# A change to a kernel

A Trainium2 kernel in raw Bass. Each change is traced through the code before it is run; then its result is given, and at the end why.

## The inputs

From the reference program:

~~~python
D_MODEL = 1024
BATCH = 1
SEQ = 256
DEPTH = 1
HEAD_DIM = 128
DSA_HEADS = 4
MOBA_HEADS = 4
IDX_HEADS = 8
IDX_DIM = 64
DSA_TOPK_MAX = 256
MOBA_BLOCK = 256
MOBA_TOPK = 3
D_FF = -(-8 * D_MODEL // 768) * 256
ROPE_THETA = 10000.0
EPS = 1e-6
NEG = -1e30
DSA_Q_BLOCK = 128
MOBA_Q_BLOCK = 32
DSA_W = DSA_HEADS * HEAD_DIM
MOBA_W = MOBA_HEADS * HEAD_DIM
IN_SIZES = (DSA_W, DSA_W, DSA_W, IDX_HEADS * IDX_DIM, IDX_DIM, IDX_HEADS,
            MOBA_W, MOBA_W, MOBA_W, D_MODEL, D_MODEL)
IN_W = sum(IN_SIZES)
N_MOD = 6
DEPTH_2 = 2
N_A_LAYERS = DEPTH_2 // 2
N_B_LAYERS = DEPTH_2 - N_A_LAYERS
D_FF_2 = 2816
CONV_WIDTH = 3
N_HEADS = 16
HEAD_DIM_2 = D_MODEL // N_HEADS
N_KV_GROUPS = 4
HEADS_PER_GROUP = N_HEADS // N_KV_GROUPS
CMP_BLOCK = 32
CMP_STRIDE = 16
CMP_HIDDEN = 4 * HEAD_DIM_2
SEL_BLOCK = 64
N_SELECT = 16
WINDOW = 512
N_BRANCH = 3
N_KV_SLOTS = 6
QUERY_CHUNK = 32
FORCE_SCORE = 1e9
MASK_SCORE = -1e30
_drawn_inputs = setup_inputs
def setup_inputs(seed=0):
    out = dict(first_inputs(seed))
    for name, value in second_inputs(seed + 1).items():
        if name != "x":
            out[name + "_2"] = value
    return out
def setup_inputs(seed=0):
    import zlib
    import numpy as np
    out = dict(_drawn_inputs(seed))
    spreads = {}
    factors = {'g_mix_norm': 3.996,
     'g_ffn_norm': 2.802,
     'g_q_dsa': 8.0,
     'g_k_dsa': 8.0,
     'g_q_moba': 8.0,
     'g_k_moba': 8.0,
     'ffn_norm_2': 4.331,
     'kv_norm_2': 8.0,
     'cmp_pos_2': 3.219,
     'cmp_b1_2': 61.434,
     'k_norm_2': 8.0,
     'q_norm_2': 8.0}
    for name, (base, spread) in spreads.items():
        noise = np.random.default_rng([zlib.crc32(name.encode()), seed]).standard_normal(out[name].shape)
        drawn = base * np.exp(spread * noise) if base else spread * noise
        out[name] = __import__('jax').numpy.asarray(drawn.astype(out[name].dtype))
    for name, factor in factors.items():
        out[name] = (out[name] * factor).astype(out[name].dtype)
    return out
~~~

## The kernel

This version passes the check below. Parts that the changes do not touch are left out, as marked.

~~~python
from contextlib import ExitStack
import numpy as np
import concourse.bass as bass
from concourse import mybir
ALU = mybir.AluOpType
ACT = mybir.ActivationFunctionType
F32 = mybir.dt.float32
F32R = mybir.dt.float32r
BF16 = mybir.dt.bfloat16
AX = mybir.AxisListType
P = 128
T = 256
TT = T // P
D = 1024
KT = D // P
FF = 2816
GC = 256
NJ = FF // GC
UNIT = 2048
RING = 3
EARLY = 6
HD = 128
# ... lines 23 to 25 left out
NQ, DH, NG = 16, 64, 4
CB, CS = 32, 16
NC = (T - CB) // CS + 1
# ... lines 29 to 33 left out
C_COSI, C_SINI, C_MASK, C_CM, C_CV, C_END = 768, 896, 1024, 1280, 1312, 1344
# ... lines 35 to 42 left out
        for tt in range(TT):
# ... lines 44 to 49 left out
    for tt in range(TT):
# ... lines 51 to 57 left out
def make_plan():
    plan, units = [], []
    def add(kind, **a):
        item = dict(a, kind=kind)
        plan.append(item)
        return item
    def lin(stage, chunk, parts, before_evac=()):
        for part in range(parts):
            add("lin", stage=stage, chunk=chunk, part=part, parts=parts, unit=len(units))
            units.append((stage, chunk, part))
        plan.extend(before_evac)
# ... lines 69 to 81 stand in the diff
        add("nq", pair=0)
        add("nmax", pair=0)
        for i in range(pairs + 4):
            if i < pairs:
# ... lines 86 to 105 left out
    def norm(n, plain):
        if plain:
            plan.extend(tgroup("norm", 4, norm=n))
            add("square")
        else:
            add("square")
            add("scale_x", norm=n)
            plan.extend(tgroup("normf", 4, norm=n))
# ... lines 114 to 125 left out
    def part(stage, chunk, number, parts, after=(), inside=()):
        subs = len(inside) if inside else 1
        for q in range(subs):
            add("lin", stage=stage, chunk=chunk, part=number, parts=parts, unit=len(units), sub=q, subs=subs)
            if inside:
                plan.extend(inside[q])
        units.append((stage, chunk, number))
        for a in after:
            plan.extend(a)
        add("then split", unit=len(units) - 1)
    def evac(stage, chunk=0):
        return [dict(kind="evac", stage=stage, chunk=chunk)]
# ... lines 138 to 173 left out
    inside = spread(steps, 4)
# ... lines 175 to 185 left out
    inside = spread(steps, 4)
# ... lines 187 to 196 left out
    part("bb", 1, 0, 1, [evac("bb", 0), mod_sum(11)])
    plan.extend(evac("bb", 1))
    add("mod_a", norm=1)
    plan.extend(tgroup("merged", 4))
# ... lines 201 to 213 stand in the diff
    part("cb", 1, 0, 2, [evac("cb", 0), conv[2]])
# ... lines 215 to 226 stand in the diff
    ffn(3, "f3", 6)
    add("xp", s=0)
    part("cm", 0, 0, 2)
# ... lines 230 to 235 left out
    plan.append(dict(kind="tp", stage="hc", g=0, c=1))
    add("cmp", s=1)
    plan.append(dict(kind="tp", stage="kc", g=0))
    norm(7, True)
    lin("qg", 0, 2)
    lin("gn", 0, 1)
# ... lines 242 to 251 stand in the diff
        while s <= upto and s < len(units):
            full.append(dict(kind="split", unit=s))
            s += 1
    for item in plan:
# ... lines 256 to 269 left out
    count = {}
    def number(key, n=1):
        count[key] = count.get(key, 0) + n
        return count[key] - n
    raw = []
    unit_raw, pair_after, pi_of = {}, {}, {}
    last_p = None
    for item in full:
# ... lines 278 to 282 left out
        if k == "mod":
            item["raw"] = len(raw)
            raw.append(("mod", item["m"], item["half"]))
        if k == "lin" and item["part"] == 0 and item.get("sub", 0) == 0:
            pi_of[item["stage"], item["chunk"]] = item["pi"] = number("pi")
# ... lines 288 to 295 stand in the diff
                item["rope"] = number("rope")
            if st in ("qb", "kb", "qa", "ka", "qg") or (st == "kv" and item["chunk"]):
                item["nq"] = number("nq")
# ... lines 299 to 310 left out
        if k == "ffn":
            item["tg"], item["hl"], item["gi"] = number("tg", NJ), number("hl", NJ), number("gi", NJ)
            for u in range(item["have"], min(item["unit"] + 3 * NJ + RING, len(units))):
                unit_raw[u] = len(raw)
# ... lines 315 to 321 stand in the diff
    find, made = {}, {}
    for item in full:
        k, st = item["kind"], item.get("stage")
# ... lines 325 to 335 left out
        if k == "lin":
            find["pi", st, item["chunk"]] = item["pi"]
            find["unit", st, item["chunk"]] = item["unit"]
        if k == "glu":
# ... lines 340 to 346 stand in the diff
    return full, units, raw, unit_raw, find, pair_after, freed
def turn(r):
    return (r - EARLY) // RING + 1
PAIRED = ("norm", "normf", "o", "merged")
def two_block_program(nc, A, out):
    plan, units, raws, unit_raw, find, pair_after, freed = make_plan()
# ... lines 353 to 358 left out
    plain = dict(ba=A["w_br_dsa"][0], bb=A["w_br_moba"][0], out1=A["w_out"][0], co=A["conv_w_out_2"][0],
                 kv=A["kv_w_2"], wo=A["nsa_w_o_2"][0])
    def unit_source(u):
        stage, c, part = units[u]
        ks = slice(4 * part, 4 * part + 4)
        if stage in in_at:
            if stage == "ki":
                return w_in[:, :, in_at["ki"]:in_at["ki"] + ID + IH], KT * (ID + IH)
            at = in_at[stage] + 512 * c
            return w_in[:, ks, at:at + 512], UNIT
        if stage in plain:
# ... lines 370 to 385 left out
    with ExitStack() as ctx:
# ... lines 387 to 389 left out
        def sem(name):
            if name not in sems:
                sems[name] = ctx.enter_context(nc.semaphore(name))
            return sems[name]
        raw = sb("raw_ring", [RING, UNIT])
        w_hi = sb("w_hi_ring", [RING, UNIT], F32R)
        w_lo = sb("w_lo_ring", [RING, UNIT], F32R)
        h_hi = sb("h_hi", [KT, T], F32R)
        h_lo = sb("h_lo", [KT, T], F32R)
        f_hi = sb("f_hi", [2, 2, T], F32R)
        f_lo = sb("f_lo", [2, 2, T], F32R)
# ... lines 401 to 404 left out
        glu_s = sb("glu_s", [TT, GC])
        glu_a = sb("glu_a", [TT, GC])
# ... lines 407 to 413 left out
        rstd = sb("rstd", [TT])
        qss = sb("qss", [TT, 8])
        qr = sb("qr", [TT, 8])
        half = sb("half", [16])
# ... lines 418 to 426 left out
        arena = sb("arena", [arena_size])
# ... lines 428 to 510 left out
        bank = [ctx.enter_context(nc.psum_tensor(f"bank{b}", [P, 512], F32)) for b in range(8)]
# ... lines 512 to 515 left out
        def wait_group(eng, tg):
            eng.wait_ge(sem(f"t_free{tg % 2}"), tg // 2 + 1)
# ... lines 518 to 522 left out
        def wait_product(eng, stage, chunk):
            eng.wait_ge(sem("unit_used"), find["unit", stage, chunk] + 1)
# ... lines 525 to 550 left out
        def _(sp):
# ... lines 552 to 569 left out
            while r < len(raws):
# ... lines 571 to 578 left out
                                sp.wait_ge(sem("raw_done"), raws[rr - RING][1] + 1 + i * 6)
# ... lines 580 to 588 left out
                if r < EARLY:
# ... lines 590 to 592 left out
                    if r == 2:
                        r1 = [A["g_mix_norm"], A["g_ffn_norm"], A["ffn_norm_2"], A["mix_norm_2"], A["kv_norm_2"], A["conv_w_2"], A["cmp_pos_2"]]
                        at = 0
# ... lines 596 to 613 left out
                sp.wait_ge(sem("x_ready"), 4 * 8)
# ... lines 615 to 617 left out
        def _(pool):
# ... lines 619 to 631 left out
            for item in plan:
# ... lines 633 to 646 left out
                if k == "evac" and item["stage"] == "qg":
                    pool.wait_ge(sem("qss_ready"), item["nq"] + 1)
                    c = item["chunk"]
                    inverse_root(rqn[:, :, 8 * c:8 * c + 8], qss[:, :, :], DH, -DH ** -0.5, "qr_ready")
                if k == "cmp" and item["s"] == 0:
                    pool.wait_ge(sem("qss_ready"), item["nq"] + 1)
                    inverse_root(qr[0:60, 0, 0:1], qss[0:60, 0, 0:1], DH, 1.0, "qr_ready")
                if k == "lin" and item["stage"] == "kv" and item["chunk"] == 0 and item["part"] == 0:
                    pool.wait_ge(sem("x_ready"), 4 * xu[5])
                    pool.dma_start(kgb[:, 0:3, :], A["k_norm_2"].rearrange("(o a) b -> o a b", o=1).to_broadcast([P, 3, DH])).then_inc(sem("small_full"), 16)
                    pool.dma_start(kgb[:, 3, :], A["q_norm_2"].to_broadcast([P, DH])).then_inc(sem("small_full"), 16)
                    pool.dma_start(w2, A["cmp_w2_2"].rearrange("s (k p) d -> p s k d", p=P)).then_inc(sem("small_full"), 16)
                    pool.dma_start(b1r[0:1], A["cmp_b1_2"].rearrange("(o s) n -> o s n", o=1)).then_inc(sem("small_full"), 16)
                    pool.memset(v_bd, 0.0)
                    pool.memset(pc, 0.0)
                    pool.memset(hc_p, 0.0).then_inc(sem("zeros_ready"), 1)
# ... lines 663 to 668 stand in the diff
                if gate is not None:
                    act.wait_ge(sem("unit_used"), gate)
                words = unit_size(u)
                act.activation(w_hi[:, u % RING, 0:words], raw[:, r % RING, 0:words], ACT.Copy)\
                   .then_inc(sem("hi_ready"), 1)
            for item in plan:
                k = item["kind"]
                if k == "init":
# ... lines 677 to 681 left out
                    act.dma_start(b_row[0:1, :], A["b_mod"][0:1, 2 * D:3 * D]).then_inc(sem("b_row_full"), 16)
# ... lines 683 to 686 left out
                if k == "square":
# ... lines 688 to 691 left out
                        act.wait_ge(sem("x_ready"), 4 * xu[n])
                        act.wait_ge(sem("rstd_ready"), n)
# ... lines 694 to 699 stand in the diff
                    if st in PAIRED or st in ("qi", "qb", "kb", "qa", "ka", "ki", "kvt", "qn", "hc", "kc", "pc", "mrow") or \
                            (st == "p" and item["it"] % 2 == 0) or (st == "pn" and item["c"] % 2 == 0):
                        act.wait_ge(sem("t_done"), tg + 1)
                    free = sem(f"t_free{tg % 2}")
                    if st == "norm":
                        col = {2: 16, 3: 48, 4: 24, 5: 64, 6: 32, 7: 56, 8: 40}[item["norm"]]
                        for kk in range(2):
                            ins = act.activation(h_hi[:, 2 * g + kk, :], b[:, kk * T:(kk + 1) * T], ACT.Copy,
                                                 scale=cols1[:, col + 2 * g + kk:col + 2 * g + kk + 1])
                        ins.then_inc(sem("hi_t"), 1)
                    elif st == "normf":
# ... lines 711 to 713 left out
                        for kk in range(2):
                            c = 2 * g + kk
                            ins = act.activation(hf[:, kk, T * (g % 2):T * (g % 2) + T], b[:, kk * T:(kk + 1) * T], ACT.Identity,
                                                 scale=mod_s[:, n, c:c + 1], bias=modc[:, n, c:c + 1])
                        ins.then_inc(sem("hi_t"), 1)
                    elif st in ("o", "merged"):
                        kt = 2 * g
                        act.activation(h_hi[:, kt:kt + 2, :].rearrange("p a b -> p (a b)"), b[:, :], ACT.Copy)\
                           .then_inc(sem("hi_t"), 1)
                    elif st in ("qb", "kb", "qa", "ka"):
                        dst = (q_t if st[0] == "q" else k_t)[:, 2 * g:2 * g + 2, :].rearrange("p a b -> p (a b)")
                        act.activation(dst, b[:, :], ACT.Copy).then_inc(free, 1)
                    elif st == "mrow":
                        if item["of"] >= 2:
                            act.wait_ge(sem("t_done"), find["sum of", item["of"] - 2] + 1)
                        act.activation(acc[:, item["of"] % 2, :], b[:, :], ACT.Copy).then_inc(free, 1)
# ... lines 730 to 830 left out
                            act.wait_ge(sem("t_done"), find["tg", "qn", (0, 1)] + 1)
# ... lines 832 to 847 left out
                        act.wait_ge(sem("t_done"), find["tg", "p", it - 2] + 1)
# ... lines 849 to 862 left out
                if k == "nexp":
                    step, half_ = divmod(item["pair"], 2)
# ... lines 865 to 868 left out
                        act.wait_ge(sem("t_done"), find["tg", "step", step - 2] + 1)
                    for j in (2 * half_, 2 * half_ + 1):
                        for br in range(2):
                            h, c = 4 * g + j, 16 + 8 * step + 2 * j + br
                            ins = act.activation(p_n[:, step % 2, 2 * j + br, 0:n], bank[j][:, br * n:br * n + n], ACT.Exp,
                                                 scale=rqp[:, qt, h:h + 1], bias=mn[:, c:c + 1], accum_out=sm[:, c:c + 1])
# ... lines 875 to 881 left out
                if k == "xp":
                    act.wait_ge(sem("xp_full"), item["s"] + 1)
                    act.activation(xp_hi[:, :, :].rearrange("p a b -> p (a b)"), xpf.rearrange("p a b -> p (a b)"),
                                   ACT.Copy).then_inc(sem("xp_hi_ready"), 1)
                if k == "glu":
                    if item["j"] == 0:
                        act.wait_ge(sem("rstd_ready"), 4)
                    act.wait_ge(sem("unit_used"), item["unit"] + 2)
                    for tt in range(TT):
                        act.activation(glu_s[:, tt, :], bank[tt][:, 0:GC], ACT.Copy, scale=rstd[:, tt:tt + 1])\
                           .then_inc(sem("sg_ready"), 1)
                    act.wait_ge(sem("t_done"), item["tg"] + 1)
                    act.activation(v_t[:, 2 * item["j"]:2 * item["j"] + 2, 2:2 + T],
                                   bank[6 + item["tg"] % 2][:, :].rearrange("p (a t) -> p a t", a=2), ACT.Copy)\
                       .then_inc(sem(f"t_free{item['tg'] % 2}"), 1)
                if k == "ffn":
                    f = item["f"]
                    if f:
                        act.wait_ge(sem("rstd_ready"), item["norm"] + 1)
                    def step(jb, i=None):
                        two = lambda a: 0 if i is None else a * 2 * i
                        def next_split(q):
                            u = item["unit"] + (2 + 3 * (jb - 1) if jb else 0) + q + RING
                            if u >= len(units) or u < item["have"]:
                                return
                            split_at(u)
                        def split_at(u):
                            act.wait_ge(sem(f"raw_full{unit_raw[u] % RING}"), 32 * turn(unit_raw[u]) + two(32))
                            act.wait_ge(sem("unit_used"), u - RING + 1 + two(3))
# ... lines 911 to 948 stand in the diff
                dve.tensor_tensor(w_lo[:, u % RING, 0:words], raw[:, r % RING, 0:words],
                                  w_hi[:, u % RING, 0:words].bitcast(F32), ALU.subtract).then_inc(sem("raw_done"), 1)
            def rope(dst, src, cos, sin, heads, w, done=None):
# ... lines 952 to 961 left out
                tick.step(ins) if done is None else ins.then_inc(sem(done), 1)
            def update(tt, nb, src, how):
                xv = x[:, tt, 512 * nb:512 * nb + 512]
                if how == "half":
                    ins = dve.scalar_tensor_tensor(xv, src, 0.5, xv, ALU.mult, ALU.add)
                elif how == "one":
                    ins = dve.tensor_tensor(xv, src, xv, ALU.add)
                else:
                    g = gt[:, how, 512 * nb:512 * nb + 512]
                    tmp = rope_a if updates[0] % 2 else rope_b
                    if updates[0] >= 2:
                        dve.wait_ge(sem("x_ready"), updates[0] - 1)
                    tick.step(dve.tensor_tensor(tmp, src, g, ALU.mult))
                    ins = dve.tensor_tensor(xv, tmp, xv, ALU.add)
                ins.then_inc(sem("x_ready"), 1)
                updates[0] += 1
            for item in plan:
# ... lines 979 to 1005 left out
                        dve.wait_ge(sem("t_done"), tg + 1)
# ... lines 1007 to 1015 left out
                        dve.wait_ge(sem("hi_t"), item["hl"] + 1)
# ... lines 1017 to 1034 left out
                        dve.wait_ge(sem("t_done"), tg + 1)
# ... lines 1036 to 1043 left out
                        dve.wait_ge(sem("t_done"), tg + 1)
                        dve.tensor_copy(pt_s[:, item["it"] % 2, 0:n], b[:, 0:n]).then_inc(free, 1)
                    if st == "pn" and item["c"] % 2:
                        dve.wait_ge(sem("t_done"), tg + 1)
# ... lines 1048 to 1050 left out
                if k == "conv":
                    wait_group(dve, find["glu tg"])
                    wait_group(dve, find["glu tg"] - 1)
                    dve.wait_ge(sem("v_t_ready"), 1)
                    for kt in (2 * item["g"], 2 * item["g"] + 1):
                        cw = [cols1[:, 72 + 8 * w + kt:73 + 8 * w + kt] for w in range(3)]
                        cv = cv_t[:, kt, :]
# ... lines 1058 to 1060 left out
                if k == "evac":
                    st, c, pi = item["stage"], item["chunk"], item["pi"]
                    b = [bank[2 * (pi % 2) + tt] for tt in range(TT)]
                    free = sem(f"pair_free{pi % 2}")
                    if st in ("ba", "bb"):
# ... lines 1066 to 1069 left out
                        for tt in range(TT):
# ... lines 1071 to 1075 left out
                            else:
                                tick.step(dve.tensor_tensor(v, b[tt][:, :], v, ALU.mult))
                                ins = dve.tensor_tensor(sig[:, tt, 0, 512 * c:512 * c + 512],
# ... lines 1079 to 1086 stand in the diff
                        if item["nq"] == 0:
                            dve.wait_ge(sem("gains_full"), 16 * 4)
                            dve.wait_ge(sem("tables_full"), 16)
# ... lines 1090 to 1103 left out
                        dve.wait_ge(sem("t_done"), find["tg", before, 1] + 1)
# ... lines 1105 to 1130 left out
                            dve.wait_ge(sem("small_full"), 16 * 4)
# ... lines 1132 to 1138 left out
                            dve.wait_ge(sem("t_done"), find["tg", "kvt", (1, 1)] + 1)
# ... lines 1140 to 1161 left out
                        dve.scalar_tensor_tensor(sc, rl[:, hh, 0:n], wi[:, item["tt"], h:h + 1], prev, ALU.mult, ALU.add)\
# ... lines 1163 to 1190 left out
                    dve.tensor_scalar(o1[:, tt, at:at + HD], bank[6 + find["tg", "p", it] % 2][:, T:T + HD], rc[:, it:it + 1], None, ALU.mult)\
# ... lines 1192 to 1251 left out
                        dve.wait_ge(sem("t_done"), find["tg", "pc", (0, 0)] + 1)
# ... lines 1253 to 1298 left out
                if k == "glu":
                    gi = item["gi"]
                    if item["j"] == 0:
                        dve.memset(v_t[:, :, 0:2], 0.0).then_inc(sem("v_t_ready"), 1)
                    for tt in range(TT):
                        dve.wait_ge(sem("sg_ready"), 2 * gi + tt + 1)
                        dve.scalar_tensor_tensor(glu_a[:, tt, :], bank[tt][:, GC:2 * GC], rstd[:, tt:tt + 1], glu_s[:, tt, :],
                                                 ALU.mult, ALU.mult).then_inc(sem("act_ready"), 1)
                if k == "ffn":
                    f = item["f"]
                    def step(jb, i=None):
                        two = lambda a: 0 if i is None else a * 2 * i
                        def next_lo(q):
                            u = item["unit"] + (2 + 3 * (jb - 1) if jb else 0) + q + RING
# ... lines 1313 to 1367 stand in the diff
                    wv = [r_[:, u % RING, 512 * kk:512 * kk + 512] for r_ in (w_hi, w_lo)]
                    for tt in range(TT):
# ... lines 1370 to 1375 stand in the diff
                for tt in range(TT):
                    pe.wait_ge(sem("act_ready"), 2 * gi + tt + 1 + two(2))
                    for kk in range(2):
                        ins = pe.transpose(bank[6 + tg % 2][:, kk * T + tt * P:kk * T + (tt + 1) * P],
                                           glu_a[:, tt, kk * P:(kk + 1) * P], ident)
                ins.then_inc(sem("t_done"), 1)
            for item in plan:
# ... lines 1383 to 1390 left out
                if k == "lin":
                    st, c, part, u, pi = item["stage"], item["chunk"], item["part"], item["unit"], item["pi"]
                    sub, subs = item.get("sub", 0), item.get("subs", 1)
                    pe.wait_ge(sem("raw_done"), u + 1)
                    b = [bank[2 * (pi % 2) + tt] for tt in range(TT)]
                    if part == 0 and sub == 0:
                        if item["pair_before"]:
                            pe.wait_ge(sem(f"pair_free{pi % 2}"), item["pair_before"])
                        if st == "wo":
                            pe.wait_ge(sem("nexp_done"), 2 * len(NSA_STEPS))
                    if st == "cm":
                        pe.wait_ge(sem("xp_ready"), c + 1)
                        if part == 0:
                            pe.wait_ge(sem("small_full"), 16 * 4)
# ... lines 1405 to 1409 left out
                        ins.then_inc(sem("unit_used"), 1)
                        continue
                    n = {"ki": 72, "gn": 48}.get(st, 512)
                    k0 = {"ba": 0, "bb": 4}.get(st, 4 * part)
# ... lines 1414 to 1433 stand in the diff
                    wait_bank(pe, tg)
                    if "outputs" in item:
                        pe.wait_ge(sem("o_ready"), item["outputs"])
# ... lines 1437 to 1461 left out
                    elif st in ("norm", "normf", "o", "merged"):
                        if st == "norm":
                            pe.wait_ge(sem("x_ready"), 4 * xu[item["norm"]] - (2 if g < 2 else 0))
# ... lines 1465 to 1475 left out
                        for kk in range(2):
                            for tt in range(TT):
                                at = (2 * g + kk) * P
                                ins = pe.transpose(b[:, kk * T + tt * P:kk * T + (tt + 1) * P], src[:, tt, at:at + P], ident)
                    elif st in ("qb", "kb", "qa", "ka", "qi"):
                        pe.wait_ge(sem("rope_done"), ("qi", "qb", "kb", "qa", "ka").index(st) + 1)
                        for kk in range(2):
                            for tt in range(TT):
                                at = (2 * g + kk) * P
# ... lines 1485 to 1489 left out
                    elif st == "cb":
                        wait_pair(pe, find["pi", "cb", g // 2])
                        for kk in range(2):
                            for tt in range(TT):
                                at = (2 * g + kk) * P
# ... lines 1495 to 1533 left out
                    ins.then_inc(sem("t_done"), 1)
# ... lines 1535 to 1597 left out
                if k == "nq":
                    step, half_ = divmod(item["pair"], 2)
# ... lines 1600 to 1612 left out
                if k == "nv":
# ... lines 1614 to 1624 left out
                    for n_, (br, kt) in enumerate(units_):
                        wait_group(pe, last - len(units_) + 1 + n_)
                        pt = pt_n[:, (unit0 + n_) % 8, :].rearrange("p (m e q) -> p m e q", m=2, e=2)
                        for e in range(2):
                            pe.matmul(b[64 * e:64 * e + 64, 0:T].rearrange("p (m q) -> p m q", m=2), vn_s[:, br, kt, DH * g:DH * g + DH],
                                      pt[:, :, e, :], start=n_ == 0, stop=False)
# ... lines 1631 to 1641 stand in the diff
                    f = item["f"]
# ... lines 1643 to 1676 stand in the diff
                        step(j)
# ... lines 1678 to 1685 stand in the diff
        "cmp_b1_2", "cmp_w2_2", "k_norm_2", "nsa_w_qg_2", "q_norm_2", "nsa_w_o_2"]
def kernel(**inputs):
# ... lines 1688 to 1698 left out
    args["const"] = nc.dram_tensor("const_dram", (P, C_END), F32, kind="ExternalInput").ap()
# ... lines 1700 to 1703 left out
~~~

## The check

Each version is built for the chip and then run in the instruction-level simulator with its race detector on. The run must end, and the outputs must be finite and agree with the reference within bounds. A version can fail by a data race, a semaphore race, a deadlock, NaN or inf, wrong values, a read of memory that it has not written, or a refusal by the build. The simulator fills memory that was never written with NaN and refuses most reads of bytes that still belong to an earlier tile.

## Change 1, to the kernel above

~~~diff
--- before.py
+++ after.py
@@ -69,13 +69,38 @@
         add("evac", stage=stage, chunk=chunk)
     def tgroup(stage, n, **a):
         return [dict(a, kind="tp", stage=stage, g=g) for g in range(n)]
-    def ffn(f, stage, norm):
-        add("ffn", f=f, stage=stage, norm=norm, unit=len(units))
+    def ffn(f, stage, norm, then=None, begun=False):
+        body = add("ffn", f=f, stage=stage, norm=norm, unit=len(units) - (2 if begun else 0), begun=begun)
         for j in range(NJ + 1):
-            if j < NJ:
+            if j < NJ and not (begun and j == 0):
                 units.extend([(stage, j, 0), (stage, j, 1)])
             if j > 0:
                 units.append((stage + "_d", j - 1, 0))
+        for q in range(4):
+            if q == 3 and then:
+                plan.extend(tgroup("norm", 2, norm=then))
+            add("dn", of=body, q=q)
+    def norm_rest(n):
+        plan.extend(tgroup("norm", 4, norm=n)[2:])
+        add("square")
+    def begin_glu(stage, norm):
+        u = len(units)
+        units.extend([(stage, 0, 0), (stage, 0, 1)])
+        add("gu", unit=u, sub=0)
+        norm_rest(norm)
+        add("gu", unit=u, sub=1)
+    def lin_out(stage, then):
+        lin(stage, 0, 2)
+        add("lin", stage=stage, chunk=1, part=0, parts=2, unit=len(units))
+        units.append((stage, 1, 0))
+        u = len(units)
+        units.append((stage, 1, 1))
+        add("lin", stage=stage, chunk=1, part=1, parts=2, unit=u, sub=0, subs=2, by_tt=True)
+        add("evac", stage=stage, chunk=1, tt=0)
+        plan.extend(tgroup("norm", 2, norm=then))
+        add("lin", stage=stage, chunk=1, part=1, parts=2, unit=u, sub=1, subs=2, by_tt=True)
+        add("evac", stage=stage, chunk=1, tt=1)
+        add("then split", unit=u)
     def nsa_attention():
         pairs, unit = 2 * len(NSA_STEPS), 0
         add("nsa")
@@ -201,13 +226,14 @@
     for c in range(2):
         lin("out1", c, 2)
     norm(1, False)
-    ffn(0, "f0", 1)
-    norm(2, True)
-    ffn(1, "f1", 2)
-    norm(3, True)
+    ffn(0, "f0", 1, then=2)
+    begin_glu("f1", 2)
+    ffn(1, "f1", 2, then=3, begun=True)
+    begin_glu("cv", 3)
     for j in range(4):
-        add("glu", j=j, unit=len(units))
-        units.extend([("cv", j, 0), ("cv", j, 1)])
+        add("glu", j=j, unit=len(units) - (0 if j else 2))
+        if j:
+            units.extend([("cv", j, 0), ("cv", j, 1)])
     conv = [[dict(kind="conv", g=g)] for g in range(4)]
     part("cb", 0, 0, 2, [conv[0]])
     part("cb", 0, 1, 2, [conv[1]])
@@ -215,12 +241,13 @@
     part("cb", 1, 1, 2, [conv[3]])
     plan.extend(evac("cb", 1))
     plan.extend(tgroup("cb", 4))
-    for c in range(2):
-        lin("co", c, 2)
-    norm(4, True)
-    ffn(2, "f2", 4)
-    norm(5, True)
-    for c in range(3):
+    lin_out("co", 4)
+    begin_glu("f2", 4)
+    ffn(2, "f2", 4, then=5, begun=True)
+    part("kv", 0, 0, 2, inside=[tgroup("norm", 4, norm=5)[2:] + [dict(kind="square")], []])
+    part("kv", 0, 1, 2)
+    plan.extend(evac("kv", 0))
+    for c in range(1, 3):
         lin("kv", c, 2, before_evac=[dict(kind="tp", stage="kvt", g=g, c=c - 1) for g in range([0, 4, 2][c])])
     norm(6, True)
     plan.extend([dict(kind="tp", stage="kvt", g=g, c=2) for g in range(2)])
@@ -242,10 +269,9 @@
     lin("qg", 1, 2, before_evac=tgroup("qn", 2, c=0))
     plan.extend(tgroup("qn", 2, c=1))
     nsa_attention()
-    for c in range(2):
-        lin("wo", c, 2)
-    norm(8, True)
-    ffn(4, "f4", 8)
+    lin_out("wo", 8)
+    begin_glu("f4", 8)
+    ffn(4, "f4", 8, begun=True)
     full, s = [], 0
     def split(upto):
         nonlocal s
@@ -288,8 +314,12 @@
             item["pair_before"] = count.get(f"pair{item['pi'] % 2}", 0)
         elif k in ("lin", "evac"):
             item["pi"] = pi_of[item["stage"], item["chunk"]]
+        if k == "lin" and item.get("by_tt") and item["sub"] == 0:
+            item["half"] = number("half")
         if k == "evac":
             st = item["stage"]
+            if item.get("tt") == 0:
+                item["half"] = count["half"] - 1
             if st not in ("out1", "co", "wo"):
                 pair_after[item["pi"]] = number(f"pair{item['pi'] % 2}") + 1
             if st in ("qi", "qb", "kb", "qa", "ka"):
@@ -315,7 +345,7 @@
                 raw.append(("unit", u))
         if k == "glu":
             item["tg"], item["gi"] = number("tg"), number("gi")
-        if k in ("ffn", "glu", "nsa"):
+        if k in ("gu", "ffn", "glu", "nsa"):
             item["pairs_before"] = [count.get(f"pair{q}", 0) for q in range(2)]
         if k in ("qk", "sm", "pv") or (k == "tp" and item["stage"] == "p"):
             item["it"] = number("it " + k)
@@ -340,7 +370,7 @@
             find["glu tg"] = item["tg"]
         if k == "mod":
             find["raw", item["m"], item["half"]] = item["raw"]
-        if k in ("lin", "ffn", "glu"):
+        if k in ("lin", "gu", "ffn", "glu"):
             item["need"] = made
     freed = [("raw_done", r[1] + 1) if r[0] == "unit" else
              ("mod_used", find["of", r[1]] + 1) if r[2] == 0 else ("t_done", find["tg", "mrow", r[1]] + 1) for r in raw]
@@ -663,6 +693,7 @@
         @block.scalar
         def _(act):
             tick = Tick(act, "act_tick")
+            after_norm = []
             act.dma_start(x[:, :, :], A["x"][0].rearrange("(t p) d -> p t d", p=P)).then_inc(sem("x_full"), 16)
             def split(u, r, gate):
                 act.wait_ge(sem(f"raw_full{r % RING}"), 32 * turn(r))
@@ -694,6 +725,9 @@
                     for tt in range(TT):
                         ins = act.activation(junk[:, :], x[:, tt, :], ACT.Square, accum_out=ss[:, tt:tt + 1])
                         tick.step(ins) if tt < TT - 1 else ins.then_inc(sem("ss_ready"), 1)
+                if k in ("square", "xp") and after_norm:
+                    u = after_norm.pop()
+                    split(u, unit_raw[u], u - RING + 1)
                 if k == "tp":
                     st, tg, g = item["stage"], item["tg"], item["g"]
                     b = bank[6 + tg % 2]
@@ -911,38 +945,34 @@
                             act.activation(w_hi[:, u % RING, :], raw[:, unit_raw[u] % RING, :], ACT.Copy)\
                                .then_inc(sem("hi_ready"), 1)
                         qs = [0, 1, 2] if jb else [0, 1]
-                        if jb < NJ:
-                            next_split(0)
-                            act.wait_ge(sem("unit_used"), item["unit"] + 3 * jb + (1 if jb else 2) + two(3))
-                            for tt in range(TT):
-                                act.activation(glu_s[:, tt, :], bank[tt][:, 0:GC], ACT.Silu,
-                                               scale=rstd[:, tt:tt + 1] if f else 1.0).then_inc(sem("sg_ready"), 1)
-                            if jb < NJ - 1:
-                                for q in qs[1:]:
-                                    next_split(q)
-                            tg = item["tg"] + jb
-                            act.wait_ge(sem("t_done"), tg + 1 + two(1))
-                            act.activation(f_hi[:, jb % 2, :, :].rearrange("p a b -> p (a b)"), bank[6 + tg % 2][:, :],
-                                           ACT.Copy).then_inc(sem("hi_t"), 1)
-                            if jb == NJ - 1:
-                                for q in qs[1:]:
-                                    next_split(q)
-                        else:
-                            u = item["unit"] + 3 * NJ - 1 + RING
-                            if u < len(units):
-                                split_at(u)
+                        next_split(0)
+                        act.wait_ge(sem("unit_used"), item["unit"] + 3 * jb + (1 if jb else 2) + two(3))
+                        for tt in range(TT):
+                            act.activation(glu_s[:, tt, :], bank[tt][:, 0:GC], ACT.Silu,
+                                           scale=rstd[:, tt:tt + 1] if f else 1.0).then_inc(sem("sg_ready"), 1)
+                        for q in qs[1:] if jb < NJ - 1 else [1]:
+                            next_split(q)
+                        tg = item["tg"] + jb
+                        act.wait_ge(sem("t_done"), tg + 1 + two(1))
+                        act.activation(f_hi[:, jb % 2, :, :].rearrange("p a b -> p (a b)"), bank[6 + tg % 2][:, :],
+                                       ACT.Copy).then_inc(sem("hi_t"), 1)
+                        if jb == NJ - 1:
+                            next_split(2)
                     first, turns = ffn_loop()
                     for j in range(first):
                         step(j)
                     with act.Fori(0, turns) as i:
                         for h in range(2):
                             step(first + h, i)
-                    for j in range(first + 2 * turns, NJ + 1):
+                    for j in range(first + 2 * turns, NJ):
                         step(j)
+                    u = item["unit"] + 3 * NJ - 1 + RING
+                    if u < len(units):
+                        after_norm.append(u)
         @block.vector
         def _(dve):
             tick = Tick(dve, "dve_tick")
-            updates, after_norm = [0], []
+            updates, after_norm, after_update = [0], [], []
             def lo_split(u, r, two=lambda a: 0):
                 dve.wait_ge(sem("hi_ready"), u + 1 + two(3))
                 words = unit_size(u)
@@ -1079,8 +1109,11 @@
                                                         sig[:, tt, 0, 512 * c:512 * c + 512], v, ALU.add)
                                 ins.then_inc(free, 1) if tt else tick(ins)
                     elif st in ("out1", "co", "wo"):
-                        wait_product(dve, st, c)
-                        for tt in range(TT):
+                        for tt in range(TT) if "tt" not in item else [item["tt"]]:
+                            if item.get("tt") == 0:
+                                dve.wait_ge(sem("half_done"), item["half"] + 1)
+                            else:
+                                wait_product(dve, st, c)
                             update(tt, c, b[tt][:, :], 0 if st == "out1" else "one")
                     elif st in ("qb", "kb", "qa", "ka"):
                         gi = ("qa", "ka", "qb", "kb").index(st)
@@ -1313,55 +1346,54 @@
                             if u >= len(units) or u < item["have"]:
                                 return
                             lo_split(u, unit_raw[u], two)
-                        if jb < NJ:
-                            next_lo(0)
-                            for tt in range(TT):
-                                dve.wait_ge(sem("sg_ready"), 2 * (item["gi"] + jb) + tt + 1 + two(2))
-                                dve.scalar_tensor_tensor(glu_a[:, tt, :], bank[tt][:, GC:2 * GC], rstd[:, tt:tt + 1] if f else 1.0,
-                                                         glu_s[:, tt, :], ALU.mult, ALU.mult).then_inc(sem("act_ready"), 1)
-                            if jb < NJ - 1:
-                                for q in ([1, 2] if jb else [1]):
-                                    next_lo(q)
-                            tg = item["tg"] + jb
-                            dve.wait_ge(sem("hi_t"), item["hl"] + jb + 1 + two(1))
-                            dve.tensor_tensor(f_lo[:, jb % 2, :, :].rearrange("p a b -> p (a b)"), bank[6 + tg % 2][:, :],
-                                              f_hi[:, jb % 2, :, :].rearrange("p a b -> p (a b)").bitcast(F32), ALU.subtract)\
-                               .then_inc(sem(f"t_free{tg % 2}"), 1)
-                            if jb == NJ - 1:
-                                for q in (1, 2):
-                                    next_lo(q)
-                        else:
-                            for nb in range(2):
-                                for tt in range(TT):
-                                    if 2 * nb + tt < 3:
-                                        dve.wait_ge(sem("d_done"), 3 * f + 2 * nb + tt + 1)
-                                    else:
-                                        dve.wait_ge(sem("unit_used"), item["unit"] + 3 * NJ)
-                                    update(tt, nb, bank[2 + 2 * tt + nb][:, :], "half" if f else 1)
+                        next_lo(0)
+                        for tt in range(TT):
+                            dve.wait_ge(sem("sg_ready"), 2 * (item["gi"] + jb) + tt + 1 + two(2))
+                            dve.scalar_tensor_tensor(glu_a[:, tt, :], bank[tt][:, GC:2 * GC], rstd[:, tt:tt + 1] if f else 1.0,
+                                                     glu_s[:, tt, :], ALU.mult, ALU.mult).then_inc(sem("act_ready"), 1)
+                        for q in [1, 2] if 0 < jb < NJ - 1 else [1]:
+                            next_lo(q)
+                        tg = item["tg"] + jb
+                        dve.wait_ge(sem("hi_t"), item["hl"] + jb + 1 + two(1))
+                        dve.tensor_tensor(f_lo[:, jb % 2, :, :].rearrange("p a b -> p (a b)"), bank[6 + tg % 2][:, :],
+                                          f_hi[:, jb % 2, :, :].rearrange("p a b -> p (a b)").bitcast(F32), ALU.subtract)\
+                           .then_inc(sem(f"t_free{tg % 2}"), 1)
                     first, turns = ffn_loop()
                     for j in range(first):
                         step(j)
                     with dve.Fori(0, turns) as i:
                         for h in range(2):
                             step(first + h, i)
-                    for j in range(first + 2 * turns, NJ + 1):
+                    for j in range(first + 2 * turns, NJ):
                         step(j)
                     u = item["unit"] + 3 * NJ - 1 + RING
                     if u < len(units):
+                        after_update.append(u - 1)
                         after_norm.append(u)
+                if k == "dn":
+                    body, q = item["of"], item["q"]
+                    nb, tt = divmod(q, 2)
+                    if q < 3:
+                        dve.wait_ge(sem("d_done"), 3 * body["f"] + q + 1)
+                    else:
+                        dve.wait_ge(sem("unit_used"), body["unit"] + 3 * NJ)
+                    update(tt, nb, bank[2 + 2 * tt + nb][:, :], "half" if body["f"] else 1)
+                    if q == 3 and after_update:
+                        u = after_update.pop()
+                        lo_split(u, unit_raw[u])
         @block.tensor
         def _(pe):
-            def free_pairs(item):
-                for q, n in enumerate(item["pairs_before"]):
-                    if n:
-                        pe.wait_ge(sem(f"pair_free{q}"), n)
+            def free_pairs(item, pairs=(0, 1)):
+                for q in pairs:
+                    if item["pairs_before"][q]:
+                        pe.wait_ge(sem(f"pair_free{q}"), item["pairs_before"][q])
             def three(dst, hi, lo, whi, wlo, start, stop):
                 pe.matmul(dst, hi, whi, start=start, stop=False)
                 pe.matmul(dst, hi, wlo, start=False, stop=False)
                 return pe.matmul(dst, lo, whi, start=False, stop=stop)
-            def glu_unit(u, half_, need=None, two=lambda a: 0):
+            def glu_unit(u, half_, need=None, two=lambda a: 0, kks=range(4)):
                 pe.wait_ge(sem("raw_done"), u + 1 + two(3))
-                for kk in range(4):
+                for kk in kks:
                     kt = 4 * half_ + kk
                     if need is not None and kt % 2 == 0:
                         wait_group(pe, need[str(kt)])
@@ -1370,6 +1402,10 @@
                         ins = three(bank[tt][:, :], h_hi[:, kt, tt * P:(tt + 1) * P], h_lo[:, kt, tt * P:(tt + 1) * P],
                                     wv[0], wv[1], kt == 0, kt == KT - 1)
                 return ins
+            def down_product(u, fb, kk, nb, tt, start, stop):
+                at = D * kk + 512 * nb
+                return three(bank[2 + 2 * tt + nb][:, :], f_hi[:, fb, kk, tt * P:(tt + 1) * P], f_lo[:, fb, kk, tt * P:(tt + 1) * P],
+                             w_hi[:, u % RING, at:at + 512], w_lo[:, u % RING, at:at + 512], start, stop)
             def glu_transposes(tg, gi, two=lambda a: 0, one=0):
                 if tg >= 2:
                     pe.wait_ge(sem(f"t_free{tg % 2}"), tg // 2 + one)
@@ -1414,20 +1450,22 @@
                     kts = range(KT) if n < 512 else range(k0, k0 + 4)
                     single = st in ("ki", "gn", "ba", "bb")
                     for q, kt in enumerate(kts):
-                        if q * subs // len(kts) != sub:
+                        if "by_tt" not in item and q * subs // len(kts) != sub:
                             continue
                         if kt % 2 == 0 and st == "wo":
                             pe.wait_ge(sem("nout_done"), kt + 2)
                         elif kt % 2 == 0:
                             wait_group(pe, item["need"][str(kt)])
                         wv = [r_[:, u % RING, n * q:n * q + n] for r_ in (w_hi, w_lo)]
-                        for tt in range(TT):
+                        for tt in range(TT) if "by_tt" not in item else [sub]:
                             first_ = q == 0 and (single or part == 0)
                             last_ = q == len(kts) - 1 and (single or part == 1)
                             ins = three(b[tt][:, 0:n], h_hi[:, kt, tt * P:(tt + 1) * P], h_lo[:, kt, tt * P:(tt + 1) * P],
                                         wv[0], wv[1], first_, last_)
                     if sub == subs - 1:
                         ins.then_inc(sem("unit_used"), 1)
+                    elif "by_tt" in item:
+                        ins.then_inc(sem("half_done"), 1)
                 if k == "tp":
                     st, tg, g = item["stage"], item["tg"], item["g"]
                     b = bank[6 + tg % 2]
@@ -1631,11 +1669,17 @@
                     for m in range(2):
                         ins = pe.matmul(b[:, m * P:(m + 1) * P], v_bd[:, g, m * P:(m + 1) * P], pc_t[:, qt, g, :], start=False, stop=m == 1)
                     ins.then_inc(sem("nv_done"), 1)
+                if k == "gu":
+                    kks = range(2 * item["sub"], 2 * item["sub"] + 2)
+                    if item["sub"] == 0:
+                        free_pairs(item, (0,))
+                    ins = glu_unit(item["unit"], 0, item["need"], kks=kks)
+                    if item["sub"]:
+                        ins.then_inc(sem("unit_used"), 1)
                 if k == "glu":
                     u, gi = item["unit"], item["gi"]
-                    if item["j"] == 0:
-                        free_pairs(item)
-                    glu_unit(u, 0, item["need"] if item["j"] == 0 else None).then_inc(sem("unit_used"), 1)
+                    if item["j"]:
+                        glu_unit(u, 0).then_inc(sem("unit_used"), 1)
                     glu_unit(u + 1, 1, item["need"] if item["j"] == 0 else None).then_inc(sem("unit_used"), 1)
                     glu_transposes(item["tg"], gi)
                 if k == "ffn":
@@ -1643,34 +1687,22 @@
                     def step(jb, i=None):
                         two = lambda a: 0 if i is None else a * 2 * i
                         u = item["unit"] + (2 + 3 * (jb - 1) if jb else 0)
-                        if jb < NJ:
-                            need = item["need"] if jb == 0 else None
+                        need = item["need"] if jb == 0 else None
+                        if jb or not item["begun"]:
                             glu_unit(u, 0, need, two).then_inc(sem("unit_used"), 1)
-                            glu_unit(u + 1, 1, need, two).then_inc(sem("unit_used"), 1)
-                            u += 2
+                        glu_unit(u + 1, 1, need, two).then_inc(sem("unit_used"), 1)
+                        u += 2
                         if jb > 0:
                             tg = item["tg"] + jb - 1
                             pe.wait_ge(sem("raw_done"), u + 1 + two(3))
                             pe.wait_ge(sem(f"t_free{tg % 2}"), tg // 2 + 1 + (0 if i is None else i))
                             fb = (jb - 1) % 2
-                            order = [(nb, tt) for nb in range(2) for tt in range(TT)] if jb == NJ else \
-                                    [(nb, tt) for tt in range(TT) for nb in range(2)]
-                            if jb == NJ:
-                                for n_, (nb, tt) in enumerate(order):
-                                    for kk in range(2):
-                                        ins = three(bank[2 + 2 * tt + nb][:, :], f_hi[:, fb, kk, tt * P:(tt + 1) * P], f_lo[:, fb, kk, tt * P:(tt + 1) * P],
-                                                    w_hi[:, u % RING, D * kk + 512 * nb:D * kk + 512 * nb + 512],
-                                                    w_lo[:, u % RING, D * kk + 512 * nb:D * kk + 512 * nb + 512], False, kk == 1)
-                                    ins.then_inc(sem("d_done" if n_ < 3 else "unit_used"), 1)
-                            else:
-                                for kk in range(2):
-                                    for nb, tt in order:
-                                        ins = three(bank[2 + 2 * tt + nb][:, :], f_hi[:, fb, kk, tt * P:(tt + 1) * P], f_lo[:, fb, kk, tt * P:(tt + 1) * P],
-                                                    w_hi[:, u % RING, D * kk + 512 * nb:D * kk + 512 * nb + 512],
-                                                    w_lo[:, u % RING, D * kk + 512 * nb:D * kk + 512 * nb + 512], jb == 1 and kk == 0, False)
-                                ins.then_inc(sem("unit_used"), 1)
-                        if jb < NJ:
-                            glu_transposes(item["tg"] + jb, item["gi"] + jb, two, 0 if i is None else i)
+                            for kk in range(2):
+                                for tt in range(TT):
+                                    for nb in range(2):
+                                        ins = down_product(u, fb, kk, nb, tt, jb == 1 and kk == 0, False)
+                            ins.then_inc(sem("unit_used"), 1)
+                        glu_transposes(item["tg"] + jb, item["gi"] + jb, two, 0 if i is None else i)
                     free_pairs(item)
                     first, turns = ffn_loop()
                     for j in range(first):
@@ -1678,8 +1710,18 @@
                     with pe.Fori(0, turns) as i:
                         for h in range(2):
                             step(first + h, i)
-                    for j in range(first + 2 * turns, NJ + 1):
+                    for j in range(first + 2 * turns, NJ):
                         step(j)
+                if k == "dn":
+                    body, q = item["of"], item["q"]
+                    u, tg = body["unit"] + 3 * NJ - 1, body["tg"] + NJ - 1
+                    nb, tt = divmod(q, 2)
+                    if q == 0:
+                        pe.wait_ge(sem("raw_done"), u + 1)
+                        wait_group(pe, tg)
+                    for kk in range(2):
+                        ins = down_product(u, (NJ - 1) % 2, kk, nb, tt, False, kk == 1)
+                    ins.then_inc(sem("d_done" if q < 3 else "unit_used"), 1)
 _INS = ["x", "c", "w_mod", "b_mod", "g_mix_norm", "g_ffn_norm", "w_in", "g_q_dsa", "g_k_dsa", "g_q_moba", "g_k_moba",
         "w_br_dsa", "w_br_moba", "w_out", "w_gate_up", "w_down", "ffn_norm_2", "ffn_w_gate_up_2", "ffn_w_down_2",
         "mix_norm_2", "conv_w_in_2", "conv_w_2", "conv_w_out_2", "kv_norm_2", "kv_w_2", "cmp_pos_2", "cmp_w1_2",
~~~

### Trace

1. The hunks in order.
 - Plan helpers: `ffn` drops its last step into four `dn` items, and takes `begun`; `norm_rest`, `begin_glu` and `lin_out` are new.
 - Plan body: f1, cv, f2 and f4 start through `gu`. `co` and `wo` go through `lin_out`. kv chunk 0 becomes `part("kv", 0, 0, 2, inside=[..., []])`.
 - Numbering: a `half` count, `pairs_before` and `need` for `gu`.
 - ACT: `after_norm` is popped at "square" or "xp". The FFN loop ends at NJ.
 - DVE: evac by `tt` on `half_done`; `dn` updates read banks 2 to 5; `after_update` is new.
 - PE: `free_pairs` by pair, `glu_unit` by `kks`, `down_product`, `by_tt` products, `gu` and `dn`.
 - The Pool block has no hunk.

2. The last down product. NJ = 11. With first unit U, the final down unit is F = U+32, equal to `body["unit"] + 3 * NJ - 1`. PE waits `raw_done` F+1 and the group `tg = body["tg"] + 10`; fb = 10 % 2 = 0, the slot that step 10 filled. q = 0, 1, 2 raise `d_done` to 3f+1..3f+3, and q = 3 raises `unit_used` to F+1. DVE waits for the same values. Each bank `2 + 2 * tt + nb` is read after its own product. The counts agree.

3. Can the norm transposes ahead of q = 3 read x too early? For g < 2 PE waits `4 * xu - 2`, the two updates q = 0 and q = 1, which are nb = 0, both tt. Groups 0 and 1 read columns 0 to 511, exactly those. DVE does those updates before the norm items in plan order, so there is neither a cycle nor an early read.

4. Does `gu` overwrite a bank still being read? It writes banks 0 and 1. After an FFN, `glu_transposes` waited for both `act_ready` values of step 10, so both readers are done. After `co` the DVE may still be reading chunk 1's tt = 1 bank. Counting chunks from the sizes, 12 input chunks, 2 each of ba, bb, out1 and cb make 20, so co takes pi 20 and 21; chunk 1 lies in banks 2 and 3. Some plan lines between are left out, but the parity fits `free_pairs(item, (0,))`. Banks 2 to 5 are next written after groups 2 and 3 waited for `4 * xu`, covering all updates.

5. `lin_out` by tt. Sub 0 finishes tt = 0 and raises `half_done` to 1 (co) or 2 (wo); the evac waits `half + 1`, the same. Norm groups 0 and 1 overwrite h_hi kt 0..3, while sub 1 reads kt 4..7. DVE reads bank 2 while PE writes bank 3. Closed.

6. Weight ring. Step 10 on DVE now does lo splits F and F+1 (`next_lo(0)`: U+29+3 = U+32 = F; `next_lo(1)`: F+1). F+2 moves to `dn` q = 3, and F+3 goes to the later pop. ACT splits F+2 in `next_split(2)`, gate `unit_used` ≥ F, met by down unit F-1. `gu` needs only F+1. ACT's F+3 waits for F+1, met by q = 3 before the square. DVE's own pop is in a left-out line; of DVE, ACT's square needs only updates already made, so no cycle appears in the printed lines.

7. kv chunk 0. `part` with `inside` of length 2 has `subs = 2` and emits two items: `kind="lin", stage="kv", chunk=0, part=0` with sub = 0, then the same with sub = 1. PE handles this: kts 0, 1 then 2, 3, one `unit_used`. Who else matches such an item? Pool does: `if k == "lin" and item["stage"] == "kv" and item["chunk"] == 0 and item["part"] == 0:`. The test has no sub. Formerly `lin("kv", 0, 2)` gave exactly one match; now there are two.

8. Running Pool by hand. First match: it waits `x_ready` ≥ `4 * xu[5]`, starts four DMAs (kgb[:, 0:3], kgb[:, 3], w2, b1r), each adding 16 to `small_full`, memsets v_bd, pc and hc_p, and adds 1 to `zeros_ready`. Second match: the `x_ready` wait is already met. The same four DMAs start again into the same bytes, and the memsets run again. Only norm and square items stand between, and Pool's work at the square (in left-out lines) could at most wait on statistics; nothing printed waits on `small_full` in Pool. So is the second DMA into kgb ordered after the first? The Trainium skill's DMA page says two DMAs through the same engine or queue are not ordered in their writes, only the completion semaphore orders them. No such wait separates the two writes to kgb, nor those to w2 and b1r.

9. Consequences downstream. Consumers wait `small_full` ≥ 16 * 4 = 64: DVE at a kv evac, PE at `cm`. The total now reaches 128, so a mixture of the eight DMAs' increments can reach 64, and the wait no longer covers the second set, which may write kgb or w2 while they are read. Likewise `zeros_ready` reaches 2, so a reader's wait for 1 does not by itself cover the second memset of v_bd, pc or hc_p. Could values be wrong instead? Each second DMA carries the same bytes, so kgb and w2 keep their values; a late memset over filled v_bd would change data, but its timing puts it near the first. The unordered access itself is the earlier finding.

10. Weighing. The FFN tail, the early glu start and the split evacuation close by the counts above. The duplicated Pool branch is certain on every schedule: two unordered DMA writes to kgb, w2 and b1r, followed by unordered readers. The doubled semaphore counts are a fault of the second kind, met only when the later waits on 64 are reached. The forecast is a data race on the buffers that Pool loads twice, with a semaphore race on `small_full` as the next likeliest report.

Verdict before the run: it fails with a data race (chance of passing: 5 in 100).

### Result

The version failed with a data race.

~~~text
RaceCondition: Single-core race (core 0)
WRITE(arena) without proper synchronization with prior op WRITE(arena) that updates small_full to 16, but this WRITE only waited on small_full >= 0. Both are SDMA packets (numbered per (queue, engine) ring, over the whole run, in the order their producers registered them): prior is packets on SWDGE queue 0 (qPoolDynamic) engines 0,1,2,3,4,5,6,7,8,9,10,11,12,13,14,15 (#0 on engine 0); current is packets on SWDGE queue 0 (qPoolDynamic) engines 0,1,2,3,4,5,6,7,8,9,10,11,12,13,14,15 (#4 on engine 0): same ring (engine 0), but no packet from #0 up to (not including) #4 carries DMB or WB, and a bit  [cut]
Prior Instruction I-960 :  PL DMACopy wait:S[x_ready]>=20 out=[dt.float32@arena_set+11968:[[20168, 128], [1, 192]]] in=[dt.float32@in_k_norm_2_dram_set:[[0, 128], [1, 192]]] queue=qPoolDynamic mode=Copy oob_is_err=True cce_op=AluOpType.bypass single_packet=False ant_dge_precooked=False  update:S[small_full]+=16
Current Instruction I-972 :  PL DMACopy wait:S[x_ready]>=20 out=[dt.float32@arena_set+11968:[[20168, 128], [1, 192]]] in=[dt.float32@in_k_norm_2_dram_set:[[0, 128], [1, 192]]] queue=qPoolDynamic mode=Copy oob_is_err=True cce_op=AluOpType.bypass single_packet=False ant_dge_precooked=False  update:S[small_full]+=16
~~~

## Trying a fix

Steps 7 and 8 found it: Pool's kv branch ignores `sub`. Message I-960 and I-972 are its two kgb[:, 0:3] loads: `small_full` reaches 16, the second waits for 0. It must fire once; choosing the item after the square keeps the former order. No similar printed slip appears.

~~~diff
--- before.py
+++ after.py
@@ -682,5 +682,5 @@
                     pool.wait_ge(sem("qss_ready"), item["nq"] + 1)
                     inverse_root(qr[0:60, 0, 0:1], qss[0:60, 0, 0:1], DH, 1.0, "qr_ready")
-                if k == "lin" and item["stage"] == "kv" and item["chunk"] == 0 and item["part"] == 0:
+                if k == "lin" and item["stage"] == "kv" and item["chunk"] == 0 and item["part"] == 0 and item["sub"] == 1:
                     pool.wait_ge(sem("x_ready"), 4 * xu[5])
                     pool.dma_start(kgb[:, 0:3, :], A["k_norm_2"].rearrange("(o a) b -> o a b", o=1).to_broadcast([P, 3, DH])).then_inc(sem("small_full"), 16)
~~~

Only the second kv item now matches, so `small_full` ends its set at 64 and `zeros_ready` at 1, as the readers expect. Pool passes the norm 5 square first, as before the change. No buffer or wait is added. The remaining risk is a fault after this point that the early stop hid, for example in the weight splits around the later `dn` items; the printed counts for those close, so a pass is likely. Chance of passing: 86 in 100.

The patched version passed the check.

The pass confirms that one run of Pool's branch removes the race and that the check finds no second fault behind it; the patched version was not run on a chip. The patch cures the fault: the duplicate DMAs, memsets and increments are gone. The split of kv chunk 0 stays, and no wait is added. What it gives up is a start of the four loads ahead of Pool's work at the norm 5 square. No other printed line needs mending.

## Why change 1 failed

A later write in one ring is not ordered after an earlier write by the ring itself; a wait on the first DMA's completion orders them. The DMA page of the Trainium skill gives this rule. Before the change, `lin("kv", c, 2)` made one item with part 0, so each buffer was loaded once.

On a chip the two reported writes carry the same bytes. The doubled increments, however, could let a wait for 64 pass before the first four loads have landed, which was not run.

The trace in hindsight. The forecast of a data race was right. Steps 7 and 8 decided it and hold. Step 4 leaned on left-out plan lines, step 6 on the unseen DVE pop, and step 8 on Pool's unseen work at the square. The result settles the last for the reported pair: nothing there made the second load wait for the first one's completion. Step 9's second fault, the doubled `small_full` and `zeros_ready`, is absent from the patched version, whose branch runs once. The second memset over `v_bd` went with it, and its effect on values was never run.

To carry over. When a change splits one plan item into several sub-items, check every engine's block, untouched ones included, for tests that match the item without the sub index and so run their loads and increments twice.
